# A change to a kernel

A Trainium2 kernel in Tile. Each change is traced through the code before it is run; then its result is given, and at the end why.

## The inputs

From the reference program:

~~~python
D_MODEL = 1024
BATCH = 1
SEQ = 256
DEPTH = 2
N_MIXERS = 2
N_LAYERS_A = (DEPTH + 1) // 2
N_LAYERS_B = DEPTH // 2
FOX_HEADS = 16
FOX_HEAD_DIM = D_MODEL // FOX_HEADS
Q_BLOCK = 128
FOX_IN = 4 * D_MODEL + FOX_HEADS
RET_HEADS = 4
RET_QK_DIM = D_MODEL // RET_HEADS
RET_V_DIM = 2 * D_MODEL // RET_HEADS
RET_CHUNK = 128
RET_IN = 2 * RET_HEADS * RET_QK_DIM + 2 * RET_HEADS * RET_V_DIM
N_GROUPS = 4
EXPERTS_PER_GROUP = 8
N_EXPERTS = N_GROUPS * EXPERTS_PER_GROUP
TOP_K = 2
EXPERT_FF = D_MODEL // 2
MOE_BLOCK = 128
EPS = 1e-6
NEG_INF = -1e30
ROPE_BASE = 10000.0
F32 = jnp.float32
CTX_LEN = 256
GRID_W = 64
MLSTM_HEADS = 4
MLSTM_HEAD_DIM = D_MODEL // 8
MLSTM_WIDTH = MLSTM_HEADS * MLSTM_HEAD_DIM
MLSTM_CHUNK = 128
FORGET_BIAS = 4.0
SGU_GROUPS = 4
SGU_WIDTH = D_MODEL // 4
SGU_CHUNK = 128
CONV_WIDTH = D_MODEL // 4
CONV_K = 31
MIX_WIDTH = MLSTM_WIDTH + SGU_WIDTH + CONV_WIDTH
FFN_HIDDEN = int(math.ceil(8 * D_MODEL / 3 / 256)) * 256
Q_OFF = 0
def setup_inputs(seed=0):
    out = dict(first_inputs(seed))
    for name, value in second_inputs(seed + 1).items():
        if name != "x":
            out[name + "_2"] = value
    return out
def setup_inputs(seed=0):
    import zlib
    import numpy as np
    out = dict(_drawn_inputs(seed))
    spreads = {}
    factors = {'ret_gn_gain': 4.829,
     'norm_mix': 3.15,
     'router_group_b': 5.827,
     'router_expert_b': 5.181,
     'norm1_g_2': 5.398,
     'mlstm_g_2': 39.253,
     'sgu_ln_g_2': 8.0,
     'sgu_ln_b_2': 8.0,
     'sgu_b_2': 8.0,
     'conv_b_2': 8.0,
     'conv_ln_g_2': 50.571,
     'conv_ln_b_2': 42.326,
     'norm2_g_2': 6.537,
     'final_g_2': 8.921}
    for name, (base, spread) in spreads.items():
        noise = np.random.default_rng([zlib.crc32(name.encode()), seed]).standard_normal(out[name].shape)
        drawn = base * np.exp(spread * noise) if base else spread * noise
        out[name] = __import__('jax').numpy.asarray(drawn.astype(out[name].dtype))
    for name, factor in factors.items():
        out[name] = (out[name] * factor).astype(out[name].dtype)
    return out
~~~

## The kernel

This version passes the check below. Parts that the changes do not touch are left out, as marked.

~~~python
import math
from contextlib import ExitStack, contextmanager
import numpy as np
import concourse.bass as bass
import concourse.tile as tile
from concourse import mybir
F32 = mybir.dt.float32
F32R = mybir.dt.float32r
I32 = mybir.dt.int32
U32 = mybir.dt.uint32
AF = mybir.ActivationFunctionType
ALU = mybir.AluOpType
AX = mybir.AxisListType
PSUM = bass.MemoryType.PSUM
D, T, P = 1024, 256, 128
EPS = 1e-6
# ... lines 17 to 53 left out
class Net:
    def __init__(self, tc, I, out, es, nw=6, dbg=None):
        self.tc, self.nc, self.I, self.out, self.es = tc, tc.nc, I, out, es
# ... lines 57 to 59 left out
        self.wp = pool("wp", nw)
        self.sm = pool("sm", 2)
# ... lines 62 to 68 left out
    def g(self):
        return self.pg.tile([P, 512], F32, tag="g", name="psg")
    def m(self):
        return self.pm.tile([P, 1024], F32, tag="m", name="psm")
    def two(self, mode):
        if mode == "f":
            return self.g(), self.g()
        t = self.m()
        return t[:, 0:512], t[:, 512:1024]
    def wload(self, src):
        rows, cols = src.shape
        w = self.wp.tile([P, 2048], F32, tag="w", name="w")
# ... lines 81 to 86 stand in the diff
        self.nc.sync.dma_start(v, src.rearrange("e p c -> p e c"))
        return v
    def copy(self, o, i, eng=None):
        if eng is None:
            self.flip ^= 1
            eng = "a" if self.flip else "v"
        if eng == "a":
            self.nc.scalar.copy(o, i)
        elif eng == "v":
            self.nc.vector.tensor_copy(o, i)
        else:
            self.nc.gpsimd.tensor_copy(o, i)
    def affine(self, o, i, scale, bias=None, eng=None):
        if eng is None:
            self.flip ^= 1
            eng = "a" if self.flip else "v"
        if eng == "a":
            self.nc.scalar.activation(o, i, AF.Identity, scale=scale, bias=0.0 if bias is None else bias)
        elif bias is None:
            self.nc.vector.tensor_scalar(o, i, scale, None, op0=ALU.mult)
        else:
            self.nc.vector.tensor_scalar(o, i, scale, bias, op0=ALU.mult, op1=ALU.add)
    def split(self, pool, tag, src, shape=None):
        nc = self.nc
        shape = shape or list(src.shape)
        h = pool.tile(shape, F32R, tag=tag + "h", name=tag + "h")
        l = pool.tile(shape, F32R, tag=tag + "l", name=tag + "l")
        nc.scalar.copy(h, src)
        eng = nc.gpsimd if tag == "w" and self.early > 0 else nc.vector
        self.early -= tag == "w"
        eng.tensor_tensor(l, src, h.bitcast(F32), op=ALU.subtract)
        return h, l
    def wparts(self, w, mode):
        k, c = w.shape[1], w.shape[2]
        if mode == "f":
            return ([w[:, j, :] for j in range(k)],)
        hs, ls = [], []
        kn = 1024 // c
        for k0 in range(0, k, kn):
            n = min(kn, k - k0)
            h, l = self.split(self.ws, "w", w[:, k0:k0 + n, :], [P, n, c])
            hs += [h[:, j, :] for j in range(n)]
            ls += [l[:, j, :] for j in range(n)]
        return hs, ls
# ... lines 131 to 147 stand in the diff
        nc, v = self.nc, self.nc.vector
        s2 = self.sm.tile([P, 2], F32, tag="s2", name="s2")
        for h in range(2):
            j, i = junk[:, b, h * 512:(h + 1) * 512], x[:, b, h * 512:(h + 1) * 512]
            if h == 0 or b == 0:
                nc.scalar.activation(j, i, AF.Square, accum_out=s2[:, h:h + 1])
            else:
                v.scalar_tensor_tensor(j, i, 1.0, i, op0=ALU.mult, op1=ALU.mult, accum_out=s2[:, h:h + 1])
        ss = self.sm.tile([P, 1], F32, tag="ss", name="ss")
        v.tensor_tensor(ss, s2[:, 0:1], s2[:, 1:2], op=ALU.add)
        return self.rstd(ss, D)
    def transposed(self, xn, b, cb):
        for kk in range(2):
            ps = self.g()
            for c in range(4):
                k = 4 * kk + c
                self.nc.tensor.transpose(ps[:, c * P:(c + 1) * P], xn[:, b, k * P:(k + 1) * P], self.ident)
# ... lines 165 to 171 stand in the diff
        if mode == "f" or shift is not None:
            t = pool.tile([P, 8, T], F32, tag=tag + "t", name="xt")
        if mode == "r":
            h = pool.tile([P, 8, T], F32R, tag=tag + "h", name="xh")
            l = pool.tile([P, 8, T], F32R, tag=tag + "l", name="xl")
        def put(k, ps, cols):
            for c in range(2):
                g, j = scale[:, k + c:k + c + 1], k + c
                if t is not None:
                    self.affine(t[:, j, cols], ps[:, c], g, shift[:, j:j + 1], "av"[c])
                else:
                    nc.scalar.activation(h[:, j, cols], ps[:, c], AF.Copy, scale=g)
                    v.scalar_tensor_tensor(l[:, j, cols], ps[:, c], g, h[:, j, cols].bitcast(F32),
                                           op0=ALU.mult, op1=ALU.subtract)
# ... lines 186 to 207 stand in the diff
        mm = [(a[:, k, :], x[:, k, :]) for k in range(8) for a, x in self.pairs(wp, xin)]
        for i, (a, x) in enumerate(mm):
            nc.tensor.matmul(ps[:16, :T], a, x, start=i == 0, stop=i == len(mm) - 1)
        gr = pool.tile([16, T], F32, tag="gr", name="gr")
        nc.scalar.activation(gr, ps[:16, :T], AF.Identity, bias=bias)
        ps = self.g()
        for b in range(2):
            nc.tensor.transpose(ps[:, b * 16:b * 16 + 16], gr[:, b * P:(b + 1) * P], self.ident[:16, :16])
        gc = pool.tile([P, 2, 16], F32, name="gc")
        nc.vector.tensor_copy(gc, ps[:, :32].rearrange("p (b c) -> p b c", b=2))
        return gc
    def fs(self, xin, wsrc, cb, mode):
        n = wsrc.shape[1]
        for n0 in range(0, n, 256):
# ... lines 222 to 224 left out
            for c in range(nn // P):
                o = ps[:, c * T:(c + 1) * T]
                mm = [(a[k][:, c * P:(c + 1) * P], x[:, k, :]) for k in range(8) for a, x in self.pairs(w, xin)]
# ... lines 228 to 232 left out
    def ts(self, xin, wsrc, cb, mode, nk=8, width=512):
        n = wsrc.shape[1]
        for n0 in range(0, n, width):
            ps = [self.g(), self.g()]
            step = 2048 // width
            for k0 in range(0, nk, step):
                kn = min(step, nk - k0)
                w = self.wparts(self.wload(wsrc[k0 * P:(k0 + kn) * P, n0:n0 + width]), mode)
                for b in range(2):
                    mm = [(x[:, k0 + k, b * P:(b + 1) * P], a[k]) for k in range(kn) for x, a in self.pairs(xin, w)]
# ... lines 243 to 250 left out
    def logsig(self, z, shape, tag):
        nc, v = self.nc, self.nc.vector
        t = lambda n: self.sm.tile(shape, F32, tag=tag + n, name=tag + n)
        e, u, w, c, o = t("e"), t("u"), t("w"), t("c"), t("o")
        v.scalar_tensor_tensor(e, z, -1.0, z, op0=ALU.mult, op1=ALU.max)
        nc.scalar.activation(e, e, AF.Exp, scale=-1.0)
# ... lines 257 to 264 left out
    def setup(self):
        nc, I, cp = self.nc, self.I, self.cp
# ... lines 267 to 272 left out
        self.x = cp.tile([P, 2, D], F32, name="x")
        for b in range(2):
            nc.sync.dma_start(self.x[:, b, :], I["x"][0, b * P:(b + 1) * P, :])
        r0 = self.wp.tile([P, 2048], F32, tag="w", name="rows0")[:16, :P]
# ... lines 277 to 284 left out
    def setup2(self):
        nc, I, cp = self.nc, self.I, self.cp
        rows = lambda a: a.rearrange("(r p) -> r p", p=P)
        r1 = self.wp.tile([P, 2048], F32, tag="w", name="rows1")[:80, :P]
        cols = cp.tile([P, 80], F32, name="cols")
        o = 0
        for n, src in [("norm_ffn", I["norm_ffn"]), ("norm1", I["norm1_g_2"]), ("norm2", I["norm2_g_2"]),
                       ("c", I["c_2"]), ("cc", I["c_ctx_2"]), ("gn", I["ret_gn_gain"])]:
            f = src.flatten() if len(src.shape) > 1 else src
            k = f.shape[0] // P
# ... lines 295 to 304 left out
        sg = self.sm.tile([P, 16], F32, name="sg16")
        nc.scalar.activation(sg, cols[:, 48:64], AF.Silu)
        nc.vector.tensor_copy(self.cc[:, :, 0:2], sg.rearrange("p (i k) -> p k i", i=2))
        self.ctx = cp.tile([P, 2, D], F32, name="ctx")
        nc.sync.dma_start(self.ctx, I["ctx_2"][0].rearrange("(b p) d -> p b d", p=P))
# ... lines 310 to 312 left out
    def setup_layer(self, l):
        nc, I, cp = self.nc, self.I, self.cp
        rows = lambda a: a.rearrange("(r p) -> r p", p=P)
        r = self.wp.tile([P, 2048], F32, tag="w", name="rows2")[:98, :P]
        b = I["b_in_2"][l]
        for n, (o, src) in enumerate([(0, b[0:2048]), (16, b[SGU_OFF:IN2]), (24, I["mlstm_g_2"][l]), (28, I["conv_b_2"][l]),
                                      (30, I["conv_ln_g_2"][l]), (32, I["conv_ln_b_2"][l])]):
            nc.sync.dma_start(r[o:o + src.shape[0] // P, :], rows(src))
# ... lines 321 to 332 left out
        self.l2[l] = dict(bq=c[:, 0:4], bk=ks, bo=c[:, 12:16], bu=c[:, 16:18], ba=c[:, 20:22], bg=c[:, 22:24],
                          mg=c[:, 24:28], cb=c[:, 28:30], cg=c[:, 30:32], cbb=c[:, 32:34],
                          cw=c[:, 34:96].rearrange("p (t c) -> p t c", c=2), gate_b=gb)
    def row_vectors(self, l, pool):
        nc, I, b = self.nc, self.I, self.I["b_in_2"][l]
        rb = pool.tile([P, 512 + 256 * 3 + 256], F32, name="rb")
        bc = lambda a, n: a.rearrange("(o n) -> o n", o=1).to_broadcast([n, a.shape[0]])
        nc.sync.dma_start(rb[:, 0:512], bc(b[1024:1536], P))
        nc.sync.dma_start(rb[:, 512:768], bc(b[SGU_OFF + 256:SGU_OFF + 512], P))
        nc.sync.dma_start(rb[:, 768:1024], bc(I["sgu_ln_g_2"][l], P))
        nc.sync.dma_start(rb[:, 1024:1280], bc(I["sgu_ln_b_2"][l], P))
        for g in range(4):
            nc.sync.dma_start(rb[g % 2 * 64:g % 2 * 64 + 64, 1280 + g // 2 * P:1280 + g // 2 * P + P],
                              bc(I["sgu_b_2"][l, g], 64))
        return dict(bv=rb[:, 0:512], sbv=rb[:, 512:768], lng=rb[:, 768:1024], lnb=rb[:, 1024:1280],
                    sb=rb[:, 1280:1536].rearrange("p (c q) -> p c q", c=2))
    def fox(self):
        nc, I, x = self.nc, self.I, self.x
        w_in, w_out = I["fox_w_in"][0], I["fox_w_out"][0]
        with ExitStack() as es:
# ... lines 353 to 358 left out
            xin = self.normed(fp, x, self.col("norm_mix", 0), None, "r")
# ... lines 360 to 362 left out
            def put(dst, scale):
                def cb(j, ps):
                    for s in range(2):
                        self.affine(dst[:64, 2 * j + s, :], ps[s * 64:(s + 1) * 64, :], scale)
                return cb
            yield from self.fs(xin, w_in[:, 0:1024], put(qa, 0.125), "r")
            z = self.sixteen(fp, xin, w_in[:, 4096:4112], bf, "r")
            lf = self.logsig(z, [P, 2, 16], "fl")
            kproj = self.fs(xin, w_in[:, 1024:2048], put(ka, 1.0), "r")
# ... lines 372 to 384 left out
            ct = f2.tile([16, 2, T], F32, tag="sc", name="ct", bufs=3)
# ... lines 386 to 390 left out
            va = fp.tile([P, 2, D], F32, name="va")
            vproj = self.ts(xin, w_in[:, 2048:3072], lambda b, n0, ps: self.copy(va[:, b, n0:n0 + 512], ps), "r")
# ... lines 393 to 395 left out
            ot = fp.tile([P, 8, T], F32, tag="xn", name="ot")
# ... lines 397 to 401 left out
            for _ in self.fs(xin, w_in[:, 3072:4096], lambda j, ps: self.copy(sg[:, j, :], ps), "r"):
# ... lines 403 to 417 left out
    def fox_heads(self, fp, f2, qa, ka, va, ot, masks):
        nc, v = self.nc, self.nc.vector
        parts = ((0, 128), (128, 384))
        def softmax(hp):
            ps = self.m()
            sc = f2.tile([P, 2, 384], F32, tag="sc", name="sc", bufs=3)
            mx = self.sm.tile([P, 4], F32, tag="fmx", name="fmx")
            su = self.sm.tile([P, 4], F32, tag="fsu", name="fsu")
            for s in range(2):
# ... lines 427 to 429 left out
                for i, (a, e) in enumerate(parts):
                    v.tensor_tensor_reduce(sc[:, s, a:e], o[:, a:e], masks[i], 1.0, NEG,
                                           op0=ALU.add, op1=ALU.max, accum_out=mx[:, 2 * s + i:2 * s + i + 1])
            v.tensor_scalar(mx, mx, -1.0, None, op0=ALU.mult)
            for s in range(2):
                for i, (a, e) in enumerate(parts):
                    j = 2 * s + i
                    self.last_exp = nc.scalar.activation(sc[:, s, a:e], sc[:, s, a:e], AF.Exp, bias=mx[:, j:j + 1],
                                                         accum_out=su[:, j:j + 1])
            v.reciprocal(su, su)
            for s in range(2):
                for i, (a, e) in enumerate(parts):
                    v.tensor_scalar(sc[:, s, a:e], sc[:, s, a:e], su[:, 2 * s + i:2 * s + i + 1], None, op0=ALU.mult)
            return sc
        def values(hp, sc):
            pt, pT = self.m(), f2.tile([P, 2, 384], F32, tag="pT", name="pT")
            po = self.g()
            for s in range(2):
                q = pt[:, s * 512:s * 512 + 384]
                for i in range(3):
                    nc.tensor.transpose(q[:, i * P:(i + 1) * P], sc[:, s, i * P:(i + 1) * P], self.ident)
# ... lines 451 to 456 left out
        held = []
# ... lines 458 to 463 left out
    def add_to(self, x):
        def cb(b, n0, ps):
            o = x[:, b, n0:n0 + ps.shape[1]]
            self.nc.vector.tensor_tensor(o, o, ps, op=ALU.add)
        return cb
    def choose(self, mp, L):
        nc, v = self.nc, self.nc.vector
        t = lambda n, *s, d=F32: mp.tile([P, 2] + list(s), d, name=n)
        grp = self.cst[:, C_GRP:C_GRP + 32]
        i8 = self.cst[:, C_I8:C_I8 + 8]
        def top(src, n):
            val, idx, f = t(n + "v", 8), t(n + "i", 8, d=U32), t(n + "f", 8)
            for b in range(2):
                v.max(out=val[:, b, :], in_=src[:, b, :])
            for b in range(2):
                v.max_index(out=idx[:, b, :], in_max=val[:, b, :], in_values=src[:, b, :])
            v.tensor_copy(f, idx)
            return val, f
        gv, gi = top(L[:, :, 0:8], "tg")
        sel, ein = t("sel", 32), t("ein", 8)
        for b in range(2):
            v.scalar_tensor_tensor(sel[:, b, :], grp, gi[:, b, 0:1], L[:, b, 8:40], op0=ALU.is_equal, op1=ALU.mult)
# ... lines 486 to 494 left out
    def spread(self, out, gi, w8):
        grp = self.cst[:, C_GRP:C_GRP + 32].rearrange("p (g i) -> p g i", g=4)
        for b in range(2):
            self.nc.vector.scalar_tensor_tensor(out[:, b, :].rearrange("p (g i) -> p g i", g=4), grp, gi[:, b, 0:1],
                                                w8[:, b:b + 1, :].to_broadcast([P, 4, 8]), op0=ALU.is_equal, op1=ALU.mult)
    def gates_of(self, mp, gv, gi, ev, ei):
        nc, v = self.nc, self.nc.vector
        t = lambda n, *s: mp.tile([P, 2] + list(s), F32, name=n)
        def softmax(val, n, name):
# ... lines 504 to 506 left out
            for b in range(2):
                nc.scalar.activation(p[:, b, :], val[:, b, 0:n], AF.Exp, bias=neg[:, b:b + 1], accum_out=s[:, b:b + 1])
            v.reciprocal(s, s)
            v.tensor_tensor(p, p, s.rearrange("p (b o) -> p b o", o=1).to_broadcast([P, 2, n]), op=ALU.mult)
# ... lines 511 to 516 left out
        v.tensor_tensor(g2, pe[:, :, 0:2], r.rearrange("p (b o) -> p b o", o=1).to_broadcast([P, 2, 2]), op=ALU.mult)
# ... lines 518 to 525 left out
    def moe(self, l):
        nc, I, x, v = self.nc, self.I, self.x, self.nc.vector
        w_gu, w_down = I["expert_w_gu"][l], I["expert_w_down"][l]
        with ExitStack() as es:
            pool = lambda n, b: es.enter_context(self.tc.tile_pool(name=n + str(l), bufs=b))
            mp, m2 = pool("mp", 1), pool("m2", 2)
            gain = self.col("norm_ffn", l)
# ... lines 533 to 536 left out
            v.tensor_tensor(wr, wr, gain.rearrange("p (k o) -> p k o", o=1).to_broadcast([P, 8, 40]), op=ALU.mult)
            br = mp.tile([P, 40], F32, name="br")
            nc.gpsimd.memset(br[:, 4:8], -3e38)
            nc.sync.dma_start(br[:, 0:4], I["router_group_b"][l:l + 1, :].to_broadcast([P, 4]))
            nc.sync.dma_start(br[:, 8:40], I["router_expert_b"][l:l + 1, :].to_broadcast([P, 32]))
# ... lines 542 to 544 left out
            xn = mp.tile([P, 2, D], F32, name="xn")
            rs = [self.rms(x, b, xn) for b in range(2)]
# ... lines 547 to 554 left out
            L = mp.tile([P, 2, 40], F32, name="L")
            for b in range(2):
                v.scalar_tensor_tensor(L[:, b, :], ps[:, b * 40:b * 40 + 40], rs[b], br, op0=ALU.mult, op1=ALU.add)
            for b in range(2):
                nc.scalar.activation(xn[:, b, :], x[:, b, :], AF.Copy, scale=rs[b])
            M, *top = self.choose(mp, L)
# ... lines 561 to 567 left out
            def places(e0, e1):
                n = e1 - e0
                for b in range(2):
                    v.tensor_tensor(oh[:, b, e0:e1], rk[:, b, e0:e1].rearrange("p (e o) -> p e o", o=1).to_broadcast([P, n, CAP]),
                                    self.cst[:, C_IOTA:C_IOTA + 32].rearrange("p (o s) -> p o s", o=1).to_broadcast([P, n, CAP]),
                                    op=ALU.is_equal)
            def gather(q):
                xg = m2.tile([P, 8, P], F32, tag="xg", name="xg")
                e0 = 4 * q
                for kk in range(2):
                    ps = self.g()
                    for c in range(4):
                        k = 4 * kk + c
                        for b in range(2):
                            nc.tensor.matmul(ps[:, c * P:(c + 1) * P], xn[:, b, k * P:(k + 1) * P],
                                             oh[:, b, e0:e0 + 4, :].rearrange("p e s -> p (e s)"), start=b == 0, stop=b == 1)
                    for c in range(4):
                        k = 4 * kk + c
                        self.affine(xg[:, k, :], ps[:, c * P:(c + 1) * P], gain[:, k:k + 1])
# ... lines 587 to 591 left out
            ps = self.g()
            nc.tensor.matmul(ps[:, 0:32], self.ones, M[:, 0, :], start=True, stop=False)
            nc.tensor.matmul(ps[:, 0:32], self.ones, M[:, 1, :], start=False, stop=True)
            cnt = mp.tile([P, 33], F32, name="cnt")
            v.tensor_copy(cnt[:, 0:32], ps[:, 0:32])
            v.tensor_reduce(cnt[:, 32:33], cnt[:, 0:32], axis=AX.X, op=ALU.max)
            cnti = mp.tile([P, 33], I32, name="cnti")
            v.tensor_copy(cnti, cnt)
            gov = mp.tile([P, 2, 32], F32, name="gov")
            v.scalar_tensor_tensor(gov, rk, float(CAP), G, op0=ALU.is_gt, op1=ALU.mult)
            self.tap("M%d" % l, M)
            self.tap("G%d" % l, G)
# ... lines 604 to 609 stand in the diff
                for b in range(2):
                    nc.gpsimd.tensor_tensor(og[:, b], oh[:, b, e0:e0 + 4, :],
                                            G[:, b, e0:e0 + 4].rearrange("p (e o) -> p e o", o=1).to_broadcast([P, 4, CAP]),
                                            op=ALU.mult)
                ps = self.g()
                for b in range(2):
                    nc.tensor.transpose(ps[:, b * P:b * P + P], og[:, b].rearrange("p e s -> p (e s)"), self.ident)
                sgt = m2.tile([P, T], F32, tag="sgt", name="sgt")
                self.copy(sgt, ps[:, 0:T])
                gu = self.m()
                for k in range(8):
                    ws = [self.wload2(w_gu[4 * q + 2 * j:4 * q + 2 * j + 2, k * P:(k + 1) * P, :]) for j in range(2)]
# ... lines 622 to 654 left out
            self.overflow(l, mp, m2, xn, gov, cnti, gain)
    def overflow(self, l, mp, m2, xn, gov, cnti, gain):
        nc, I, x, v, tc = self.nc, self.I, self.x, self.nc.vector, self.tc
        top = nc.values_load(cnti[0:1, 32:33], min_val=0, max_val=T)
        with tc.If(top > CAP):
            xT = mp.tile([P, 8, T], F32, tag="big", name="oxT")
            for b in range(2):
                self.transposed(xn, b, lambda k, ps: [self.affine(xT[:, k + c, b * P:(b + 1) * P], ps[:, c], gain[:, k + c:k + c + 1])
# ... lines 663 to 695 left out
    def retention(self):
        nc, I, x, v = self.nc, self.I, self.x, self.nc.vector
        w_in, w_out = I["ret_w_in"][0], I["ret_w_out"][0]
        with ExitStack() as es:
            pool = lambda n, b: es.enter_context(self.tc.tile_pool(name=n, bufs=b))
            self.ws = pool("rws", 3)
            rp, r2 = pool("rp", 1), pool("r2", 2)
            xin = self.normed(rp, x, self.col("norm_mix", 1), None, "r", tag="rx")
# ... lines 704 to 707 left out
            for dst, c0 in ((qr, 0), (kr, 1024)):
                hold = []
                def rot(j, ps):
# ... lines 711 to 714 left out
                    a = r2.tile([P, 2, T], F32, tag="ra", name="ra")
                    s = r2.tile([P, 2, T], F32, tag="rb", name="rb")
# ... lines 717 to 721 left out
                yield from self.fs(xin, w_in[:, c0:c0 + 1024], rot, "r")
            sc = []
            for h in range(4):
# ... lines 725 to 729 left out
                s = rp.tile([P, 384], F32, name="sc%d" % h)
                v.tensor_tensor(s, ps[:, :384], rt[:, 2 * T + h * 384:2 * T + h * 384 + 384], op=ALU.mult)
                sc.append(s)
            og = rp.tile([P, 2, 4, 512], F32, tag="xn", name="og")
            for h in range(4):
                vh = r2.tile([P, 2, 512], F32, tag="vh", name="vh")
                yield from self.ts(xin, w_in[:, 2048 + h * 512:2560 + h * 512], lambda b, n0, ps: self.copy(vh[:, b, :], ps), "r")
                for b in range(2):
                    ps = self.g()
                    if b == 0:
                        nc.tensor.matmul(ps, sc[h][:, 0:128], vh[:, 0, :], start=True, stop=True)
                    else:
                        nc.tensor.matmul(ps, sc[h][:, 128:256], vh[:, 0, :], start=True, stop=False)
                        nc.tensor.matmul(ps, sc[h][:, 256:384], vh[:, 1, :], start=False, stop=True)
                    mv = self.bn(ps)
                    rs = self.rstd(mv[:, 1:2], 1)
                    v.tensor_scalar(og[:, b, h, :], ps, mv[:, 0:1], rs, op0=ALU.subtract, op1=ALU.mult)
                def gate(b, n0, ps):
                    s = r2.tile([P, 512], F32, tag="sl", name="sl")
                    nc.scalar.activation(s, ps, AF.Silu)
                    nc.gpsimd.tensor_tensor(og[:, b, h, :], og[:, b, h, :], s, op=ALU.mult)
                yield from self.ts(xin, w_in[:, 4096 + h * 512:4608 + h * 512], gate, "r")
# ... lines 752 to 755 left out
            for j in range(8):
# ... lines 757 to 761 left out
                t = r2.tile([P, 2, T], F32, tag="ra", name="yt")
# ... lines 763 to 768 left out
            for n0 in range(0, D, 512):
# ... lines 770 to 780 left out
    def bn(self, src):
        st = self.sm.tile([P, 6], F32, tag="bns", name="bns")
        mv = self.sm.tile([P, 2], F32, tag="bnm", name="bnm")
        self.nc.vector.bn_stats(st, src)
        self.nc.vector.bn_aggr(mv, st)
        return mv
    def mods(self, l):
        nc, I, v = self.nc, self.I, self.nc.vector
        rows = [self.cp.tile([P, 512], F32, name="modr%d%d" % (l, n)) if n else
                self.wp.tile([P, 2048], F32, tag="w", name="modr")[:, :512] for n in range(3)]
# ... lines 791 to 812 left out
        sc = self.cp.tile([P, 2, 2, 8], F32, name="msc%d" % l)
        for w, (o, n) in enumerate(((8, "norm1"), (32, "norm2"))):
            for i in range(2):
                v.scalar_tensor_tensor(sc[:, w, i, :], mT[:, o:o + 8, i], 1.0, self.col(n, l), op0=ALU.add, op1=ALU.mult)
        sh = self.cp.tile([P, 2, 2, 8], F32, name="msh%d" % l)
        for w, o in enumerate((0, 24)):
            v.tensor_copy(sh[:, w], mT[:, o:o + 8, :].rearrange("p k i -> p i k"))
        self.l2[l]["sc"], self.l2[l]["sh"] = sc, sh
    def gate(self, l, w, i, pool):
        n, j0 = ((1, 0), (2, 2))[w]
        t = pool.tile([P, D], F32, tag="kt", name="gate")
        for h in range(2):
            r = 32 * (j0 + h) + i
            ps = self.g()
            self.nc.tensor.matmul(ps, self.ident[:, r:r + 1].to_broadcast([P, P]), self.l2[l]["mrow"][n],
# ... lines 828 to 839 stand in the diff
            yp = bp.tile([P, 4, 94] if grid else [P, 2, 286], F32, name="yp%d" % i)
            nc.gpsimd.memset(yp, 0.0)
            y1 = bp.tile([P, T], F32, tag="gr", name="y1") if grid else None
            ag = bp.tile([P, 2, T], F32, tag="ag", name="ag")
            yield from self.fs(xin, w_in[:, CONV_OFF + 256:CONV_OFF + 512], lambda j, ps: nc.scalar.activation(
                ag[:, j, :], ps, AF.Sigmoid, bias=L["bg"][:, j:j + 1]), mode)
            def glu(j, ps):
                r4 = lambda a: a.rearrange("p (r w) -> p r w", r=4)
                a, s = ps, ag[:, j, :]
                o = y1 if grid else yp[:, j, 15:271]
                if grid and j == 0:
                    o, a, s = yp[:, :, 15:79], r4(a), r4(s)
                v.scalar_tensor_tensor(o, a, L["ba"][:, j:j + 1], s, op0=ALU.add, op1=ALU.mult)
            pre = self.gates(bp, gc)
            yield
            yield from self.fs(xin, w_in[:, CONV_OFF:CONV_OFF + 256], glu, mode)
            acc = self.conv_taps(L, grid, bp, yp, y1)
# ... lines 857 to 862 stand in the diff
            kT[:, j, :], ps, 128.0 ** -0.5, L["bk"][:, j:j + 1], eng="a"), mode)
        va = bp.tile([P, 2, 4, 129], F32, name="va")
        nc.gpsimd.memset(va[:, :, :, 128:129], 1.0)
        yield from self.ts(xin, w_in[:, 1024:1536], lambda b, n0, ps: v.tensor_tensor(
            va[:, b, :, 0:128], ps.rearrange("p (h e) -> p h e", h=4), L["bv"].rearrange("p (h e) -> p h e", h=4), op=ALU.add), mode)
        kt = bp.tile([P, 2, 4, P], F32, name="kt")
        for b in range(2):
            ps = self.g()
            for h in range(4):
                nc.tensor.transpose(ps[:, h * P:(h + 1) * P], kT[:, h, b * P:(b + 1) * P], self.ident)
            self.copy(kt[:, b], ps.rearrange("p (h e) -> p h e", h=4))
        if full:
            yield from self.fs(xin, w_in[:, 0:512], lambda j, ps: self.affine(qT[:, j, :], ps, 1.0, L["bq"][:, j:j + 1], "a"), mode)
        yield from self.mlstm(l, i, mode, bp, b2, pre, qT, kT, kt, va, full)
        if not full:
            return
        uT = bp.tile([P, 2, T], F32, name="uT")
        yield from self.fs(xin, w_in[:, SGU_OFF:SGU_OFF + 256], lambda j, ps: nc.scalar.activation(
            uT[:, j, :], ps, AF.Gelu_apprx_tanh, bias=L["bu"][:, j:j + 1]), mode)
        yT = bp.tile([P, 8, T], F32, tag="xn", name="yT")
        conv = self.conv_norm(L, bp, acc, yT, mode)
        next(conv)
        vn = bp.tile([P, 2, 256], F32, name="vn")
        def sguv(b, n0, ps):
            v.tensor_tensor(vn[:, b, :], ps, L["sbv"], op=ALU.add)
            nc.scalar.activation(vn[:, b, :], vn[:, b, :], AF.Gelu_apprx_tanh)
            mv = self.bn(vn[:, b, :])
            rs = self.rstd(mv[:, 1:2], 1)
            v.tensor_scalar(vn[:, b, :], vn[:, b, :], mv[:, 0:1], rs, op0=ALU.subtract, op1=ALU.mult)
            nc.gpsimd.tensor_tensor(vn[:, b, :], vn[:, b, :], L["lng"], op=ALU.mult)
            nc.gpsimd.tensor_tensor(vn[:, b, :], vn[:, b, :], L["lnb"], op=ALU.add)
        yield from self.ts(xin, w_in[:, SGU_OFF + 256:SGU_OFF + 512], sguv, mode, width=256)
        next(conv, None)
        sO = bp.tile([P, 4, T], F32, name="sO")
        yield from self.fs(xin, w_in[:, 1536:2048], lambda j, ps: nc.scalar.activation(
            sO[:, j, :], ps, AF.Sigmoid, bias=L["bo"][:, j:j + 1]), mode)
        self.sgu(l, L, bp, vn, uT, yT, mode)
# ... lines 900 to 910 left out
        self.post(l, L, bp, sO, yT)
# ... lines 912 to 915 left out
        for hh in halves:
            ps = {h: [self.g(), self.g()] for h in hh}
            for k0 in (4, 0):
                for h in hh:
                    w = self.wparts(self.wload(w_out[k0 * P:(k0 + 4) * P, h * 512:(h + 1) * 512]), mode)
                    for b in range(2):
# ... lines 922 to 924 left out
                        if k0 == 0:
                            t = b2.tile([P, 512], F32, tag="w1", name="res")
# ... lines 927 to 930 left out
    def ffn(self, l, i, mode, bp, b2):
        nc, I, v, L = self.nc, self.I, self.nc.vector, self.l2[l]
        x = self.x if i == 0 else self.ctx
        xin = self.normed(bp, x, L["sc"][:, 1, i], L["sh"][:, 1, i], mode)
        w_gu, w_dn = I["w_gu_2"][l], I["w_down_2"][l]
        acc = [self.m(), self.m()] if mode == "r" else None
        nr = FFN // 256
        todo = None
        def down(r, hin):
            w = self.wparts(self.wload(w_dn[r * 256:(r + 1) * 256, :]), mode)
            for b in range(2):
                for half in range(2):
                    o = acc[b][:, half * 512:(half + 1) * 512] if acc else self.g()
                    mm = [(h[:, k, b * P:(b + 1) * P], a[k][:, half * 512:(half + 1) * 512])
                          for k in range(2) for h, a in self.pairs(hin, w)]
                    for n, (h, a) in enumerate(mm):
                        nc.tensor.matmul(o, h, a, start=(r == 0 or not acc) and n == 0,
                                         stop=(r == nr - 1 or not acc) and n == len(mm) - 1)
                    if not acc:
                        t = b2.tile([P, 512], F32, tag="w1", name="res")
                        xs = x[:, b, half * 512:(half + 1) * 512]
                        v.tensor_tensor(t, o, g2[:, half * 512:(half + 1) * 512], op=ALU.mult)
                        nc.gpsimd.tensor_tensor(xs, xs, t, op=ALU.add)
        for r in range(nr):
            h = b2.tile([P, 2, T], F32, tag="w0", name="ffh")
            yield from self.fs(xin, w_gu[:, r * 256:(r + 1) * 256],
                               lambda j, ps: nc.scalar.activation(h[:, j, :], ps, AF.Silu), mode)
            yield from self.fs(xin, w_gu[:, FFN + r * 256:FFN + (r + 1) * 256],
                               lambda j, ps: v.tensor_tensor(h[:, j, :], h[:, j, :], ps, op=ALU.mult), mode)
            if r == 0:
                g2 = self.gate(l, 1, i, bp)
            hin = self.split(b2, "ff", h) if mode == "r" else (h,)
            if todo:
                down(*todo)
                yield
            todo = (r, hin)
        down(*todo)
        yield
        if acc:
            for b in range(2):
                for half in range(2):
                    add = acc[b][:, half * 512:(half + 1) * 512]
                    t = b2.tile([P, 512], F32, tag="w1", name="res")
                    xs = x[:, b, half * 512:(half + 1) * 512]
                    v.tensor_tensor(t, add, g2[:, half * 512:(half + 1) * 512], op=ALU.mult)
                    v.tensor_tensor(xs, xs, t, op=ALU.add)
    def gates(self, bp, gc):
# ... lines 978 to 993 left out
        for d in range(2):
            for c in range(2):
                ps = self.g()
                for h in range(4):
                    nc.tensor.matmul(ps[:, h * P:(h + 1) * P], u[:, d, c, h:h + 1].to_broadcast([P, P]), self.ident,
                                     start=True, stop=True)
                j = bp.tile([P, P], F32, tag="mxj", name="mxj")
                for h in range(4):
                    v.tensor_tensor_reduce(j, ps[:, h * P:(h + 1) * P], (self.low, self.up)[d], 1.0, NEG,
                                           op0=ALU.add, op1=ALU.max, accum_out=mx[:, d, c, h:h + 1])
        return bc, u, mx
    def mlstm(self, l, i, mode, bp, b2, pre, qT, kT, kt, va, full):
        nc, v = self.nc, self.nc.vector
        bc, u, mx = pre
        L = self.l2[l]
        if i == 1:
            st = L["state"] = dict(m=self.cp.tile([P, 2, 4], F32, name="mst%d" % l),
# ... lines 1011 to 1013 left out
        else:
            st, zero = L["state"], False
        hs = None
        if full:
            hs = self.hs = bp.tile([P, 2, 4, P], F32, name="hs")
        for step in range(2):
            last = i == 0 and step == 1
# ... lines 1021 to 1026 left out
            if full:
                for d in range(2):
                    c = ch[d]
                    cols = slice(c * P, (c + 1) * P)
# ... lines 1031 to 1039 left out
                    for h in range(4):
                        nc.tensor.matmul(ps[:, h * P:(h + 1) * P], nr[:, h:h + 1].to_broadcast([P, P]), self.ident,
                                         start=True, stop=True)
                    E = b2.tile([P, 4, P], F32, tag="w0", name="E")
                    mask = (self.up, self.low)[d].rearrange("p (o q) -> p o q", o=1).to_broadcast([P, 4, P])
# ... lines 1045 to 1050 left out
                    num = b2.tile([P, 4, 129], F32, tag="w1", name="num")
                    if not zero:
                        pq = self.two(mode)
                        for hp in range(2):
# ... lines 1055 to 1058 left out
                            for s in range(2):
                                h = 2 * hp + s
                                nc.scalar.activation(num[:, h, :], ps[:, s * 129:(s + 1) * 129], AF.Copy, scale=wi[:, h:h + 1])
# ... lines 1062 to 1076 left out
                    dnb = dn.rearrange("p (h o) -> p h o", o=1).to_broadcast([P, 4, P])
# ... lines 1078 to 1083 left out
            if last:
                return
            ps = self.g()
            for d in range(2):
                r = (127, 0)[d]
                nc.tensor.matmul(ps[:, d * 8:d * 8 + 8], self.ident[:, r:r + 1].to_broadcast([P, P]),
# ... lines 1090 to 1103 left out
            for d in range(2):
                v.tensor_tensor(mn[:, d], lastc[:, d, 0], lastc[:, d, 1], op=ALU.add)
                ks = b2.tile([P, 4, P], F32, tag="w0", name="ks")
                v.tensor_tensor(ks, kt[:, ch[d]], kw[:, d].rearrange("p (h o) -> p h o", o=1).to_broadcast([P, 4, P]), op=ALU.mult)
# ... lines 1108 to 1119 left out
            st, zero = dict(m=mn, c=cn), False
            yield
    def sgu(self, l, L, bp, vn, uT, yT, mode):
# ... lines 1123 to 1131 left out
        for c in range(2):
# ... lines 1133 to 1139 left out
            v.tensor_tensor(o, ps[:, 0:256].rearrange("p (b q) -> p b q", b=2),
                            L["sb"][:, c:c + 1, :].to_broadcast([P, 2, P]), op=ALU.add)
            nc.gpsimd.tensor_tensor(yT[:, 4 + c, :], yT[:, 4 + c, :], uT[:, c, :], op=ALU.mult)
    def conv_taps(self, L, grid, bp, yp, y1):
        nc, v = self.nc, self.nc.vector
        cw, cb = L["cw"], L["cb"]
        acc = bp.tile([P, 2, T], F32, tag="ag", name="cacc")
        for c in range(2):
# ... lines 1148 to 1162 left out
            for t in range(n, 31):
                if t == n:
                    part = bp.tile(list(o.shape), F32, tag="cpa", name="cpart")
                    nc.scalar.activation(part, win(t), AF.Copy, scale=cw[:, t, c:c + 1])
                else:
                    tmp = bp.tile(list(o.shape), F32, tag="cpt", name="ctmp", bufs=2)
                    nc.scalar.activation(tmp, win(t), AF.Copy, scale=cw[:, t, c:c + 1])
# ... lines 1170 to 1173 left out
    def conv_norm(self, L, bp, acc, yT, mode):
# ... lines 1175 to 1177 left out
        for b in range(2):
# ... lines 1179 to 1182 left out
            rs = self.rstd(mv[:, 1:2], 1)
            v.tensor_scalar(n[:, b, :], ps[:, 0:256], mv[:, 0:1], rs, op0=ALU.subtract, op1=ALU.mult)
        yield
        pq = self.two(mode)
        for c in range(2):
# ... lines 1188 to 1190 left out
            nc.scalar.activation(yT[:, 6 + c, :], ps[:, 0:256], AF.Silu, scale=L["cg"][:, c:c + 1], bias=L["cbb"][:, c:c + 1])
    def post(self, l, L, bp, sO, yT):
        nc, v, hs = self.nc, self.nc.vector, self.hs
        ss = bp.tile([P, 8], F32, name="hss")
        for b in range(2):
            for h in range(4):
                j = bp.tile([P, P], F32, tag="mxj", name="hj")
                nc.scalar.activation(j, hs[:, b, h, :], AF.Square, accum_out=ss[:, b * 4 + h:b * 4 + h + 1])
        rs = self.rstd(ss, P)
        for b in range(2):
            v.tensor_tensor(hs[:, b], hs[:, b], rs[:, b * 4:b * 4 + 4].rearrange("p (h o) -> p h o", o=1).to_broadcast([P, 4, P]),
                            op=ALU.mult)
        for hp in range(2):
            ps = self.g()
            for s in range(2):
                for b in range(2):
                    nc.tensor.transpose(ps[:, s * 256 + b * P:s * 256 + b * P + P], hs[:, b, 2 * hp + s, :], self.ident)
            for s in range(2):
# ... lines 1209 to 1224 stand in the diff
            due += ratio
            while due >= 1.0:
                due -= 1.0
                next(side, None)
    def run(self):
        I = self.I
        def drain(*gens):
            for gen in gens:
                for _ in gen:
                    pass
        @contextmanager
# ... lines 1236 to 1245 left out
        drain(side)
        with pools("ca") as (bp, b2):
            side = self.mixer(0, 1, "f", bp, b2)
            self.weave(self.moe(0), side, 0.6)
            drain(side)
        def later():
            yield from self.setup_layer(1)
            yield from self.mods(1)
        side = later()
        self.weave(self.retention(), side, 0.6)
        drain(side)
        with pools("cb") as (bp, b2):
            def ctx():
                yield from self.ffn(0, 1, "f", bp, b2)
                yield from self.mixer(1, 1, "f", bp, b2, full=False)
# ... lines 1261 to 1271 stand in the diff
_INS = ["x", "fox_w_in", "fox_b_f", "fox_w_out", "ret_w_in", "ret_gn_gain", "ret_w_out", "norm_mix", "norm_ffn",
        "router_group_w", "router_group_b", "router_expert_w", "router_expert_b", "expert_w_gu", "expert_w_down",
        "norm_final", "c_2", "ctx_2", "c_ctx_2", "w_mod_2", "b_mod_2", "norm1_g_2", "w_in_2", "b_in_2", "mlstm_g_2",
        "sgu_ln_g_2", "sgu_ln_b_2", "sgu_w_2", "sgu_b_2", "conv_w_2", "conv_b_2", "conv_ln_g_2", "conv_ln_b_2",
        "w_out_2", "norm2_g_2", "w_gu_2", "w_down_2", "final_g_2"]
_OUTS = [((1, 256, 1024), "float32")]
def kernel(**inputs):
    import numpy as _np
    import concourse.bacc as _bacc
    import concourse.tile as _tile
    from concourse import mybir as _mybir
# ... lines 1283 to 1285 left out
    for name in _INS:
        a = _np.ascontiguousarray(inputs[name])
        arrays[f"in_{name}_dram"] = a
        args[name] = nc.dram_tensor(f"in_{name}_dram", a.shape, _mybir.dt.from_np(a.dtype), kind="ExternalInput").ap()
    a = constants()
    arrays["in_cst_dram"] = a
    args["cst"] = nc.dram_tensor("in_cst_dram", a.shape, _mybir.dt.from_np(a.dtype), kind="ExternalInput").ap()
    shape, dtype = _OUTS[0]
    out = nc.dram_tensor("out_0_dram", shape, _mybir.dt.from_np(_np.dtype(dtype)), kind="ExternalOutput").ap()
# ... lines 1295 to 1298 left out
~~~

## The check

Each version is built for the chip and then run in the instruction-level simulator with its race detector on. The run must end, and the outputs must be finite and agree with the reference within bounds. A version can fail by a data race, a semaphore race, a deadlock, NaN or inf, wrong values, a read of memory that it has not written, or a refusal by the build. The simulator fills memory that was never written with NaN and refuses most reads of bytes that still belong to an earlier tile. Tile gives a tile its slot at its first write; tiles of one tag take their slots in the order in which the code first writes them, while other ready work may be reordered; a deadlock over slots is found when the kernel is built.

## Change 1, to the kernel above

~~~diff
--- before.py
+++ after.py
@@ -81,6 +81,12 @@
         v = w[:, :rows // P * cols].rearrange("p (k c) -> p k c", c=cols)
         self.nc.sync.dma_start(v, src.rearrange("(k p) c -> p k c", p=P))
         return v
+    def wtile(self):
+        return self.wp.tile([P, 2048], F32, tag="w", name="w").rearrange("p (b d) -> p b d", b=2)
+    def gain(self, src):
+        g = self.wtile()[:, 0, :]
+        self.nc.sync.dma_start(g, src.rearrange("(o d) -> o d", o=1).to_broadcast([P, D]))
+        return g
     def wload2(self, src):
         w = self.wp.tile([P, 2048], F32, tag="w", name="w")
         v = w.rearrange("p (e c) -> p e c", e=2)
@@ -131,17 +137,20 @@
     def pairs(self, a, b):
         return [(a[0], b[0])] if len(a) == 1 else [(a[0], b[0]), (a[1], b[0]), (a[0], b[1])]
     def rstd(self, ss, n, eps=EPS):
-        v, shape = self.nc.vector, list(ss.shape)
-        t = lambda k, d=F32: self.sm.tile(shape, d, tag="rs%s%d" % (k, ss.free_size()), name="rs")
-        h, f, y, q = t("h"), t("f"), t("y", I32), t("q")
-        v.tensor_scalar(h, ss, 1.0 / n, eps, op0=ALU.mult, op1=ALU.add)
+        h = self.sm.tile(list(ss.shape), F32, tag="rsh%d" % ss.free_size(), name="rsh")
+        self.nc.vector.tensor_scalar(h, ss, 1.0 / n, eps, op0=ALU.mult, op1=ALU.add)
+        return self.rsqrt(h)
+    def rsqrt(self, h):
+        v, shape = self.nc.vector, list(h.shape)
+        t = lambda k, d=F32: self.sm.tile(shape, d, tag="rs%s%d" % (k, h.free_size()), name="rs")
+        f, y, q, g = t("f"), t("y", I32), t("q"), t("g")
         v.tensor_copy(f, h.bitcast(I32))
         v.tensor_scalar(y, f, -0.5, float(0x5f3759df), op0=ALU.mult, op1=ALU.add)
-        v.tensor_scalar(h, h, -0.5, None, op0=ALU.mult)
+        v.tensor_scalar(g, h, -0.5, None, op0=ALU.mult)
         y = y.bitcast(F32)
         for _ in range(3):
             v.tensor_tensor(q, y, y, op=ALU.mult)
-            v.tensor_tensor(q, q, h, op=ALU.mult)
+            v.tensor_tensor(q, q, g, op=ALU.mult)
             v.scalar_tensor_tensor(y, q, 1.5, y, op0=ALU.add, op1=ALU.mult)
         return y
     def rms(self, x, b, junk):
@@ -165,7 +174,22 @@
             q = ps.rearrange("p (c t) -> p c t", c=4)
             cb(4 * kk, q[:, 0:2])
             cb(4 * kk + 2, q[:, 2:4])
-    def normed(self, pool, x, scale, shift, mode, tag="x"):
+    def twice(self, x, b, y, g, junk):
+        nc, v = self.nc, self.nc.vector
+        s = self.sm.tile([P, 2, 2], F32, tag="s4", name="s4")
+        for i in range(2):
+            c = slice(i * 512, (i + 1) * 512)
+            (v if b else nc.gpsimd).tensor_tensor(y[:, b, c], x[:, b, c], g[:, c], op=ALU.mult)
+            nc.scalar.activation(junk[:, b, c], x[:, b, c], AF.Square, accum_out=s[:, 0, i:i + 1])
+            v.scalar_tensor_tensor(junk[:, b, c], y[:, b, c], 1.0, y[:, b, c], op0=ALU.mult, op1=ALU.mult,
+                                   accum_out=s[:, 1, i:i + 1])
+        h = self.sm.tile([P, 2], F32, tag="twh", name="twh")
+        v.tensor_tensor(h, s[:, :, 0], s[:, :, 1], op=ALU.add)
+        v.tensor_scalar(h, h, 1.0 / D, None, op0=ALU.mult)
+        v.tensor_scalar(h[:, 0:1], h[:, 0:1], EPS, None, op0=ALU.add)
+        v.scalar_tensor_tensor(h[:, 1:2], h[:, 0:1], EPS, h[:, 1:2], op0=ALU.mult, op1=ALU.add)
+        return self.rsqrt(h)
+    def normed(self, pool, x, scale, shift, mode, tag="x", first=None):
         nc, v = self.nc, self.nc.vector
         xn = pool.tile([P, 2, D], F32, tag="xn", name="xn")
         t = h = l = None
@@ -186,22 +210,30 @@
             if t is not None and h is not None:
                 nc.scalar.copy(h[:, k:k + 2, cols], t[:, k:k + 2, cols])
                 v.tensor_tensor(l[:, k:k + 2, cols], t[:, k:k + 2, cols], h[:, k:k + 2, cols].bitcast(F32), op=ALU.subtract)
+        if first is not None:
+            junk = self.wtile()
         for b in range(2):
-            rs = self.rms(x, b, xn)
+            if first is None:
+                rs, src = self.rms(x, b, xn), x
+            else:
+                r2 = self.twice(x, b, xn, first, junk)
+                rs, src = r2[:, 1:2], xn
             for i in range(2):
-                o, q = (a[:, b, i * 512:(i + 1) * 512] for a in (xn, x))
+                o, q = (a[:, b, i * 512:(i + 1) * 512] for a in (xn, src))
                 if i:
                     nc.scalar.activation(o, q, AF.Copy, scale=rs)
                 else:
                     v.tensor_scalar(o, q, rs, None, op0=ALU.mult)
             self.transposed(xn, b, lambda k, ps: put(k, ps, slice(b * P, (b + 1) * P)))
+            if first is not None:
+                v.scalar_tensor_tensor(x[:, b, :], x[:, b, :], r2[:, 0:1], first, op0=ALU.mult, op1=ALU.mult)
         if mode == "r":
             self.early = 3
             return h, l
         return (t,)
     def sixteen(self, pool, xin, wsrc, bias, mode):
         nc = self.nc
-        w = pool.tile([P, 8, 16], F32, name="w16")
+        w = self.wp.tile([P, 2048], F32, tag="w", name="w16")[:, :P].rearrange("p (k c) -> p k c", k=8)
         nc.sync.dma_start(w, wsrc.rearrange("(k p) c -> p k c", p=P))
         wp = (w,) if mode == "f" else self.split(pool, "w16", w)
         ps = self.g()
@@ -604,6 +636,8 @@
             yield
             for q in range(8):
                 e0 = 4 * q
+                if q == 7 and l == 1:
+                    self.fgain = self.gain(I["norm_final"])
                 if q:
                     xg = gather(q)
                 og = m2.tile([P, 2, 4, CAP], F32, tag="og", name="og")
@@ -828,12 +862,11 @@
                                   start=True, stop=True)
             self.copy(t[:, h * 512:(h + 1) * 512], ps)
         return t
-    def mixer(self, l, i, mode, bp, b2, full=True):
+    def mixer(self, l, i, mode, bp, b2, full=True, first=None):
         nc, I, v, L = self.nc, self.I, self.nc.vector, self.l2[l]
-        L = dict(L, **self.row_vectors(l, bp))
         x = self.x if i == 0 else self.ctx
         w_in = I["w_in_2"][l]
-        xin = self.normed(bp, x, L["sc"][:, 0, i], L["sh"][:, 0, i], mode)
+        xin = self.normed(bp, x, L["sc"][:, 0, i], L["sh"][:, 0, i], mode, first=first)
         gc = self.sixteen(bp, xin, w_in[:, GATE_OFF:GATE_OFF + 16], L["gate_b"], mode)
         grid = i == 0
         if full:
@@ -857,6 +890,7 @@
         else:
             pre = self.gates(bp, gc)
             yield
+        L = dict(L, **self.row_vectors(l, bp))
         qk = bp.tile([P, 8, T], F32, tag="xt" if mode == "r" else "qk", name="qk")
         qT, kT = qk[:, 0:4, :], qk[:, 4:8, :]
         yield from self.fs(xin, w_in[:, 512:1024], lambda j, ps: self.affine(
@@ -1209,16 +1243,21 @@
                 h = 2 * hp + s
                 v.scalar_tensor_tensor(yT[:, h, :], ps[:, s * 256:(s + 1) * 256], L["mg"][:, h:h + 1], sO[:, h, :],
                                        op0=ALU.mult, op1=ALU.mult)
-    def final_norm(self, gain, last):
+    def last_norm(self):
         nc, v, x = self.nc, self.nc.vector, self.x
-        g = self.wp.tile([P, 2048], F32, tag="w", name="fg")[:, :D]
-        nc.sync.dma_start(g, gain.rearrange("(o d) -> o d", o=1).to_broadcast([P, D]))
-        junk = self.wp.tile([P, 2048], F32, tag="w", name="sq").rearrange("p (b d) -> p b d", b=2)
+        g, junk, y = self.gain(self.I["final_g_2"]), self.wtile(), self.wtile()
         for b in range(2):
             rs = self.rms(x, b, junk)
-            v.scalar_tensor_tensor(x[:, b, :], x[:, b, :], rs, g, op0=ALU.mult, op1=ALU.mult)
-            if last:
-                nc.sync.dma_start(self.out[0, b * P:(b + 1) * P, :], x[:, b, :])
+            for i in range(2):
+                c = slice(i * 512, (i + 1) * 512)
+                (v if i else nc.gpsimd).tensor_tensor(y[:, b, c], x[:, b, c], g[:, c], op=ALU.mult)
+            for i in range(2):
+                c = slice(i * 512, (i + 1) * 512)
+                if i:
+                    nc.scalar.activation(y[:, b, c], y[:, b, c], AF.Copy, scale=rs)
+                else:
+                    v.tensor_scalar(y[:, b, c], y[:, b, c], rs, None, op0=ALU.mult)
+                nc.sync.dma_start(self.out[0, b * P:(b + 1) * P, c], y[:, b, c])
     def weave(self, main, side, ratio):
         due = 0.0
         for _ in main:
@@ -1261,11 +1300,10 @@
             side = ctx()
             self.weave(self.moe(1), side, 1.0)
             drain(side)
-        self.final_norm(I["norm_final"], False)
         for l in range(2):
             with pools("x%d" % l) as (bp, b2), self.tc.tile_pool(name="ws%d" % l, bufs=3) as self.ws:
-                drain(self.mixer(l, 0, "r", bp, b2), self.ffn(l, 0, "r", bp, b2))
-        self.final_norm(I["final_g_2"], True)
+                drain(self.mixer(l, 0, "r", bp, b2, first=None if l else self.fgain), self.ffn(l, 0, "r", bp, b2))
+        self.last_norm()
 def build(tc, I, out):
     with ExitStack() as es:
         Net(tc, I, out, es).run()
~~~

### Trace

1. The diff, in order.
   - `wtile` and `gain` are new: [P,2048] tiles of pool `wp`, tag "w". `gain` broadcasts a DRAM row into the first 1024 columns.
   - `rstd` is split into `rstd` and `rsqrt`. The -0.5 product now goes to new tile `g`, not back into `h`. Tags are "rsh%d" and "rsf/y/q/g%d" in `sm`.
   - `twice` is new: two sums of squares into `s` [P,2,2], tag "s4", and `h` [P,2], tag "twh".
   - `normed` takes `first`: junk from `wp`, source `xn`, and a late write of `x`.
   - `sixteen` moves its weights from `pool` to a "w" slot.
   - `moe(1)` at q == 7 loads `self.fgain`.
   - `mixer` gains `first`, and `row_vectors` moves after the gates.
   - `final_norm` becomes `last_norm`, with tiles g, junk and y. `run` drops the first final norm.

2. `sixteen`. The tile slice `[:, :P]` is [P,128], and "p (k c) -> p k c" with k=8 gives [P,8,16]. The DMA source `wsrc.rearrange("(k p) c -> p k c")` on [1024,16] is also [P,8,16]. In mode "r", `split` takes `list(src.shape)` = [P,8,16] and writes h and l in full. Its engine test is `tag == "w"`, and the tag is "w16", so `early` is unchanged. In mode "f", `a[:, k, :]` reads [P,16], all written by the DMA. The method has no yield, so the slot's last reader is emitted before any later "w" tile. This closes.

3. `rsqrt`. For a [P,1] input: h = ss/n + eps; f is the integer bits as a float; y = -0.5·f + magic, stored as I32; g = -0.5·h. Each pass does q = y², q = q·g, y = (q+1.5)·y, which is the same iteration as before with h renamed. `g` is written before `q * g`. Inside `twice`, h is [P,2] and gets its own tags of size 2. With two buffers, b=0 and b=1 each have an `rsy2` tile, and r2 of b=0 is last read at the end of trip b=0.

4. `twice`, by indices. Trip i=0: y[:,b,0:512] = x·g; the Square of x writes its sum into s[:,0,0]; the sum of y² goes into s[:,1,0]. Trip i=1 fills s[:,0,1] and s[:,1,1]. Then `s[:, :, 0] + s[:, :, 1]` gives column 0 = Σx² and column 1 = Σy². All four cells are written before that add. Junk halves are written by ScalarE and then by VectorE, a same-tile write order that Tile sequences. GpSimd touches only SBUF. All operands start at partition 0, so the quadrant hang on VectorE has no trigger.

5. Is the fused algebra right? Let m1 = mean x² and r1 = 1/√(m1+ε). The old code made x' = x·g·r1 and then r' = 1/√(mean x'² + ε). The product g·x·r1·r' equals y/√(m2 + ε/r1²) = y/√(m2 + ε(m1+ε)). The code divides both sums by D, adds EPS to column 0, then sets column 1 = h0·EPS + h1. This matches. `rs = r2[:, 1:2]` scales `xn` (y), and `r2[:, 0:1]` scales x by `first`, which gives x'. Both scale operands are [P,1] fp32 slices of the bitcast y. EPS keeps h0 positive, so no zero reaches column 0; column 1 has the product on top of m2.

6. The in-place scaling: o and q are both the same range of `xn`. ScalarE handles i=1 and VectorE i=0. The Trainium skill's VectorE page warns about partial overlap in two-port modes; here the overlap is exact, source element onto itself, so no element is overwritten before its own read.

7. Does any reader see x before x'? The late write is in `normed`, before any residual update in `mixer(0,0)`, and Tile orders by access history. Trip b=0 writes only x[:,0], trip b=1 reads x[:,1]. The ctx side branch works on `self.ctx`. For l=1, `first` is None, so the gain is applied once.

8. `fgain` holds a "w" slot for a long time. It is loaded at q=7 of `moe(1)` and last read in `normed` of layer 0. Between come the expert loads of q=7, the overflow block, and `w16`-free steps up to junk. Can this starve six slots? Slots are taken from a free pool, so one held tile leaves five. The printed gate/up loop takes two `wload2` tiles per k, and their matmuls do not depend on `fgain`, so they release. In `normed`, fgain plus junk is two slots, and fgain's last reader needs junk and x, neither of which waits on a later "w" tile. `mods` likewise keeps a "w" tile `modr` for a while. The expert-down and overflow loads are among lines left out; nothing printed holds six at once.

9. First-write order for tag "w": fgain by DMA at once, junk after fgain, `w16` after junk. In `last_norm`: g by DMA, junk by the first Square in `rms`, y afterwards. The code order and the dependency order agree. No inversion is found.

10. Does the name `gain` inside `moe` shadow the method? The local is `gain = self.col(...)`, while the call is `self.gain(...)`, an attribute. `I` is bound in `moe`. q reaches 7 because `weave` runs main to its end, so `self.fgain` exists before `run` reads it.

11. `row_vectors` moved. Before it, the code reads L["sc"], ["sh"], ["gate_b"], ["bg"], ["ba"], and `conv_taps` reads ["cw"], ["cb"]; all are in `self.l2[l]`. The new keys bv, sbv, lng, lnb and sb are read by the `va` projection, `sguv` and `sgu`, all after the new line. It lies outside the if/else, so full=False has it too. Closures over L see the rebound dict, a superset. `mlstm` uses `self.l2[l]` itself and is unaffected.

12. `last_norm`. y halves: i=0 multiplied by GpSimd, i=1 by VectorE; then VectorE scales half 0 and ScalarE half 1, each followed by its own DMA to out[0, rows, c]. Four DMAs cover 2×2 blocks of 128×512, the whole output. Junk in `rms` is [P,2,1024], as required.

13. Space. New `sm` tags hold 1 to 8 floats each, a few hundred bytes over two buffers, while the per-mixer [P,8,16] tile leaves its pool. Growth is small; the total cannot be formed from the printed lines.

14. Weighing. No step reached a fault. The riskiest access is `first` read in `normed` across the rest of `moe(1)`; it closes on the free-pool slot allocation, with `self.fgain = self.gain(...)` written and held by its later reader. The remaining doubt is slot pressure in unseen lines. The forecast is a pass.

Verdict before the run: it passes the check (chance of passing: 86 in 100).

### Result

The version deadlocked.

~~~text
DeadlockException: Deadlock detected!
Tile w_10116 (needed by I-10049, BassTileConditionalBlock from kernel.py::693) is waiting for a slot of tag 'w' (without tag= or offset=, a tile's tag is its name) of pool 'wp' (bufs=6); only 1 of that tag's slots is held (by w_9826), but this control-flow block can't start until as many are free as its body uses.
If the tiles on a line above must be live at the same time, raise bufs= for their tag or give some of them another tag.
  line 1333, in kernel: with _tile.TileContext(nc) as tc:
~~~

## Trying a fix

The block of `kernel.py::693`, counted from the hunk offsets, is `with tc.If(top > CAP):` in `overflow`. By the message, this control-flow block can't start until as many slots of tag `w` are free as its body uses. Pool `wp` has six, `w_9826` holds one, and five are too few, so the body uses six; its loads are likely among the left-out lines. The holder fits `self.fgain`: `moe(1)` writes it at `q == 7`, before its closing `self.overflow(...)`, while its last reader is `normed` in `mixer(0, 0)`, after the block. Neither can go first. Step 8 weighed single slots and missed this joint demand. The repair writes `fgain` after that block. Loading in `run`, before the mixers, needs no extra space. No other printed "w" tile is carried across the conditional.

~~~diff
--- before.py
+++ after.py
@@ -637,6 +637,4 @@
             for q in range(8):
                 e0 = 4 * q
-                if q == 7 and l == 1:
-                    self.fgain = self.gain(I["norm_final"])
                 if q:
                     xg = gather(q)
@@ -1301,4 +1299,5 @@
             self.weave(self.moe(1), side, 1.0)
             drain(side)
+        self.fgain = self.gain(I["norm_final"])
         for l in range(2):
             with pools("x%d" % l) as (bp, b2), self.tc.tile_pool(name="ws%d" % l, bufs=3) as self.ws:
~~~

The gain now takes its slot after the conditional, since tiles of tag "w" are first written in code order, and no printed control flow lies between it and `normed`. There `fgain` and `junk` hold two of six slots, and their readers need no later "w" tile. No space is added, and the fused norm stays. What remains is a second fault hidden behind the build failure, such as a value error in `twice`; that seems unlikely. Chance of passing: 90 in 100.

The patched version passed the check.

The run confirms that the build now orders every instruction and the outputs pass; the patched version was not run on a chip. The patch cures the fault: no gain crosses the conditional. It keeps the fused norm and gives up the load at `q == 7`, so the gain can no longer be loaded ahead of the conditional. That the body's loads fill the left-out lines remains a guess.

## Why change 1 failed

The deciding rule comes from the message: this control-flow block can't start until as many slots of tag `w` are free as its body uses, so it cannot make do with five and wait inside. Before the change, `final_norm(I["norm_final"], False)` loaded its gain after `moe(1)`, and each of its "w" tiles was first written behind the conditional. The change wrote `self.fgain` before the conditional and read it last after it. The message names the holder only as `w_9826`; that it is this tile is borne out by the patch, which moves this load alone and passes.

On a chip. The build stops while the instructions are being ordered, so no program exists and nothing reaches a chip.

The trace in hindsight. Step 8 went wrong. It asked about slot pressure, then closed the question with "Slots are taken from a free pool, so one held tile leaves five", treating the overflow block as ordinary streamed loads that can make do with five slots. A conditional block is scheduled as one unit, and, as the message puts it, this one can't start until as many slots of the tag are free as its body uses. Step 8 even listed "the overflow block" among the things between the load and the reader, and looked only for six tiles held at once.

Three printed places showed the danger: the load at `q == 7`, `self.overflow(l, mp, m2, xn, gov, cnti, gain)` with `with tc.If(top > CAP):` after the loop, and `first=None if l else self.fgain` after `moe(1)`. How many slots the body uses was not printed, so the trace could only have named this as the open count.

Step 9 checked only first-write order, and step 14 repeated the closure as what made the riskiest access safe; neither supports a pass.

To carry over. When a change lengthens the life of a tile of a rotating tag, at either end, look for a control-flow block such as `tc.If` between its first write and last read. If the body uses the same tag, count the slots it needs together, with every tile held across the block and not used in it, as `self.fgain` was here, subtracted from `bufs`.
